# A change to a kernel

A Trainium2 kernel in raw Bass. Each change is traced through the code before it is run; then its result is given, and at the end why.

## The inputs

From the reference program:

~~~python
D_MODEL = 1024
BATCH = 1
SEQ = 1024
DEPTH = 1
D_MIX = D_MODEL
SB_HEAD_DIM = 64
D_SB = D_MIX // 2
SB_HEADS = D_SB // SB_HEAD_DIM
BLOCK_Q = 128
D_LRU = D_MIX // 4
LRU_BLOCKS = 4
LRU_BLOCK = D_LRU // LRU_BLOCKS
LRU_CONV_WIDTH = 4
LRU_C = 8.0
D_CONF = D_MIX // 4
CONF_CONV_WIDTH = 31
D_IN = 3 * D_SB + 2 * D_LRU + 2 * D_CONF
N_GROUPS = 4
EXPERTS_PER_GROUP = 8
N_EXPERTS = N_GROUPS * EXPERTS_PER_GROUP
TOP_K_FINE = 2
D_EXPERT = D_MODEL // 2
MOE_BLOCK = 256
EPS = 1e-6
DEPTH_2 = 2
GRID_W = 64
CTX_LEN = 256
DEEPNORM_ALPHA = (2 * DEPTH_2) ** 0.25
DEEPNORM_BETA = (8 * DEPTH_2) ** -0.25
LN_EPS = 1e-6
N_EVEN = (DEPTH_2 + 1) // 2
N_ODD = DEPTH_2 // 2
GLA_HEADS = 4
GLA_DK = 64
GLA_DV = 128
GLA_QK_W = GLA_HEADS * GLA_DK
GLA_V_W = GLA_HEADS * GLA_DV
GLA_GATE_RANK = 16
GLA_TAU = 16.0
GLA_CHUNK = 64
MLA_HEADS = 8
MLA_NOPE = 64
MLA_ROPE = 32
MLA_V = 64
MLA_Q_RANK = 256
MLA_KV_RANK = 128
MLA_V_W = MLA_HEADS * MLA_V
MLA_SCALE = (MLA_NOPE + MLA_ROPE) ** -0.5
def setup_inputs(seed=0):
    out = dict(first_inputs(seed))
    for name, value in second_inputs(seed + 1).items():
        if name != "x":
            out[name + "_2"] = value
    return out
def setup_inputs(seed=0):
    import zlib
    import numpy as np
    out = dict(_drawn_inputs(seed))
    spreads = {}
    factors = {'k_norm_g': 2.785,
     'lru_ba': 8.0,
     'lru_bx': 6.201,
     'conf_ln_b': 4.255,
     'conf_pw_b': 2.903,
     'ctx_2': 8.0,
     'c_ctx_2': 4.153,
     'ada_b_2': 5.148,
     'gla_b_2': 8.0,
     'gla_norm_g_2': 8.0,
     'mla_q_norm_g_2': 8.0,
     'mla_w_uq_2': 6.905,
     'mla_kv_norm_g_2': 8.0,
     'sgu_b_2': 4.841}
    for name, (base, spread) in spreads.items():
        noise = np.random.default_rng([zlib.crc32(name.encode()), seed]).standard_normal(out[name].shape)
        drawn = base * np.exp(spread * noise) if base else spread * noise
        out[name] = jnp.asarray(drawn.astype(out[name].dtype))
    for name, factor in factors.items():
        out[name] = (out[name] * factor).astype(out[name].dtype)
    return out
~~~

## The kernel

This version passes the check below. Parts that the changes do not touch are left out, as marked.

~~~python
from contextlib import ExitStack
import concourse.bass as bass
from concourse import mybir
F32 = mybir.dt.float32
F32R = mybir.dt.float32r
I32 = mybir.dt.int32
U32 = mybir.dt.uint32
ALU = mybir.AluOpType
ACT = mybir.ActivationFunctionType
AX = mybir.AxisListType.X
ADD, SUB, MUL, MAX, MIN = ALU.add, ALU.subtract, ALU.mult, ALU.max, ALU.min
EPS = 1e-6
# ... lines 13 to 16 left out
    def up(self, *key):
        self.n += self.step
        assert not Signal.settled or self.count[key] == self.n, (self.sem, key)
        self.count[key] = self.n
        return self.sem, self.step
    def at(self, *key):
        return self.sem, self.count[key] if Signal.settled else self.count.get(key, 0)
# ... lines 24 to 26 left out
    def up(self, *key):
        return self.base.up(self.stage, *key)
    def at(self, *key):
        return self.base.at(self.stage, *key)
# ... lines 31 to 42 left out
    def wait_ge(self, sem, value):
        if value > self.had.get(id(sem), 0):
            self.had[id(sem)] = value
            self.e.wait_ge(sem, value)
# ... lines 47 to 51 left out
        self.banks, self.bank, self.before, self.empty = banks, {}, {}, {}
        self.start()
    def start(self):
        self.at, self.held = {}, {}
    def take(self, key, order):
        n = self.at.get(order, 0)
        self.at[order] = n + 1
# ... lines 59 to 61 left out
        self.before[key] = self.held.get(b)
# ... lines 63 to 118 left out
def build(nc, A, out):
    constants_at = {}
    at = 0
# ... lines 122 to 128 left out
    with ctx:
        MEM = ctx.enter_context(nc.sbuf_tensor("mem", [128, 401 * K4 // 2], F32))
# ... lines 131 to 142 left out
        def mem(kb, shape, p=128):
# ... lines 144 to 841 left out
        ITEMS = [(hp, qt) for hp in range(4) for qt in range(8)]
        N_AT = len(ITEMS)
        CHUNK = [(s, c) for s, (hp, qt) in enumerate(ITEMS) for c in range(1 + qt // 4)]
        TURNS = [(s, b) for s, (hp, qt) in enumerate(ITEMS) for b in range(1 + qt // 2)]
# ... lines 846 to 894 left out
        def keys_tensor(p, s):
            hp, qt = ITEMS[s]
            n = 128 * qt + 128
            for c in range(1 + qt // 4):
# ... lines 899 to 902 left out
                for h in range(2):
                    q0 = 64 * h
                    last = mm(p, pss[h][:, 0:w], QK[q0:q0 + 64, hp, 128 * qt:128 * qt + 128],
                              QK[q0:q0 + 64, 4 + hp, 512 * c:512 * c + w], True, True)
                last.then_inc(*at_pe.up("z", k))
        def turn_left_tensor(p, s):
            hp, qt = ITEMS[s]
            p.wait_ge(*at_dve.at("left", s, 1))
            for b in range(1 + qt // 2):
                ps = take_bank(p, 4 + TURNS.index((s, b)) % 2, "t", s, b)
                for kb in range(2 * b, min(2 * b + 2, qt + 1)):
# ... lines 914 to 919 left out
        def weighted_tensor(p, s):
            hp, qt = ITEMS[s]
            g, G = qt // 2, s // 2
# ... lines 923 to 936 left out
        def turn_left_copy(p, s):
            hp, qt = ITEMS[s]
            G = s // 2
            for b in range(1 + qt // 2):
                nk = min(2, qt + 1 - 2 * b)
# ... lines 942 to 948 left out
                p.e.activation(RT[G % 2][:, 2 * b:2 * b + nk, :, 128 * (qt % 2):128 * (qt % 2) + 128],
# ... lines 950 to 980 left out
        def keep_scalar(p, s):
            hp, qt = ITEMS[s]
            n = 128 * qt + 128
            for c in range(1 + qt // 4):
# ... lines 985 to 1021 left out
        def left_vector(p, s):
            hp, qt = ITEMS[s]
            n = 128 * qt + 128
            p.wait_ge(*at_act.at("keep", CHUNK.index((s, qt // 4))))
# ... lines 1026 to 1029 left out
        def weighted_vector(p, s):
            hp, qt = ITEMS[s]
            g, G = qt // 2, s // 2
# ... lines 1033 to 1035 left out
        def attention_pool(p):
            conf_pool(p)
            for s in range(N_AT):
                hp, qt = ITEMS[s]
                v = KP[s % 3][:, :, 128 * qt:128 * qt + 128]
                p.wait_ge(*at_act.at("keep", CHUNK.index((s, qt // 4))))
# ... lines 1042 to 1333 left out
            p.then(p.e.tensor_tensor(o, o, iota, ADD), rt_dve, "at", *key)
# ... lines 1335 to 2101 left out
        gl_pe, gl_act, gl_dve, up_pool = sig("gla_pe"), sig("gla_act"), sig("gla_dve"), sig("up_pool")
# ... lines 2103 to 2120 left out
        def row_mask_pool(p, n):
            p.then(p.e.memset(RM[n], 1.0), up_pool, "rm1", n)
            p.e.memset(RM[n][:, ::64], 0.0).then_inc(*up_pool.up("rm", n))
        def zero_pool(p, u):
            for m in HALVES[u % 2]:
                for hh in range(2):
                    p.e.memset(ATT[u % 2][m][hh], 0.0).then_inc(*up_pool.up("zero", u, m, hh))
# ... lines 2128 to 2231 left out
        def own_sums_vector(p, u):
# ... lines 2233 to 2236 left out
            p.wait_ge(*up_pool.at("rm", u // 2))
# ... lines 2238 to 2559 left out
        def scores_vector(p, u, m):
# ... lines 2561 to 2565 left out
            for hh in range(2):
                p.wait_ge(*up_pool.at("zero", 0 if u == 2 else u, m, hh))
# ... lines 2568 to 2570 left out
        QT, KT, MV = mem(48, [8, 1024], p=96), mem(80, [8, 1280], p=96), mem(122, [10, 512])
# ... lines 2572 to 2575 left out
        UP = [("qr", 0, 0), ("qr", 0, 1), ("rope", 0, 0), ("rope", 0, 1), ("kn", 0, 0), ("qn", 0, 0), ("kn", 1, 0), ("qn", 1, 0),
              ("kn", 2, 0), ("qn", 2, 0), ("qr", 1, 0), ("qr", 1, 1), ("kn", 3, 0), ("qn", 3, 0)] + \
# ... lines 2578 to 2581 left out
        up_pe, up_act, up_dve = [Later(x, "up") for x in (gl_pe, gl_act, gl_dve)]
# ... lines 2583 to 2588 left out
        def up_sync(p):
            p.wait_ge(*ev_pe.at("mg", 3, 768))
            for j in range(2):
                p.e.dma_start(WQN[:, j, :].rearrange("p (h x) -> p h x", h=8), uq[:, j, :, 0:64]).then_inc(*wml_in.up("qn", j))
# ... lines 2593 to 2613 left out
        def up_tensor(p):
# ... lines 2615 to 2623 left out
            for name, a, b in UP:
# ... lines 2625 to 2628 left out
                elif name == "qn":
                    for half in range(2):
                        ps = take(p, "qn", a, half, order=UB)
                        for j in range(2):
                            last = mm(p, ps[:, :], WQN[:, j, 128 * a:128 * a + 128], CQL[:, j, 512 * half:512 * half + 512], j == 0, j == 1)
                        last.then_inc(*up_pe.up("qn", a, half))
# ... lines 2635 to 2652 left out
                p.wait_ge(*mg_out[f % 2].at(f))
        def up_scalar(p):
            gla_read(p)
            lk_there(p)
            p.e.activation(KT[64:96, 0, 0:256], LK[64:96, 0:256], ACT.Copy).then_inc(*up_act.up("kr"))
            for name, a, b in UP:
                if name == "kn":
                    for o, n in CHUNKS:
                        p.wait_ge(*up_pe.at("kn", a, o))
                        p.e.activation(KT[0:64, 2 * a + 1, o:o + n], PB.ps("kn", a, o)[64:128, 0:n], ACT.Copy).then_inc(*up_act.up("kn", a, o))
                elif name == "qn":
                    for half in range(2):
                        p.wait_ge(*up_pe.at("qn", a, half))
                        p.e.activation(QT[0:64, 2 * a + 1, 512 * half:512 * half + 512], PB.ps("qn", a, half)[64:128, :], ACT.Copy
                                       ).then_inc(*up_act.up("qn", a, half))
                elif name == "qr":
                    k = ROPES.index((a, b))
                    p.wait_ge(*up_pe.at("qr", k))
                    if k >= 2:
                        p.wait_ge(*up_dve.at("qt", k - 2))
                    p.e.activation(RQ[k % 2], PB.ps("qr", k), ACT.Copy).then_inc(*up_act.up("qr", k))
                    PB.frees(("qr", k), up_act.at("qr", k))
                elif name == "rope":
                    if a == 0:
                        turned_queries_scalar(p, a, b)
                else:
                    p.wait_ge(*up_pe.at("mv", a))
                    p.e.activation(MV[:, a, :], PB.ps("mv", a), ACT.Copy).then_inc(*up_act.up("mv", a))
                    PB.frees(("mv", a), up_act.at("mv", a))
                first_scalar(p, UP.index((name, a, b)) - 6)
                if UP.index((name, a, b)) == 8:
                    gates_silu_scalar(p)
        def gates_silu_scalar(p):
            p.wait_ge(*mg_back.at())
            for j in range(4):
                p.e.activation(MG[:, j, :], MG[:, j, :], ACT.Silu).then_inc(*up_act.up("mg", j))
            p.e.preload_act_table_set(LN_EXP)
        def turned_queries_scalar(p, a, b):
            k, s0 = ROPES.index((a, b)), slice(512 * b, 512 * b + 512)
            p.wait_ge(*up_dve.at("qr", k))
            for q in (1, 3):
                p.e.activation(QT[64:96, 4 * a + q, s0], RQ[k % 2][32 * q:32 * q + 32, :], ACT.Copy).then_inc(*up_act.up("qt", k, q))
        def up_vector(p):
            gla_read(p)
            p.wait_ge(*rope_in.at())
            for half in range(2):
                s0 = slice(512 * half, 512 * half + 512)
                lk = LK[64:96, 256 + 512 * half:768 + 512 * half]
                ko = KT[64:96, 0, 256 + 512 * half:768 + 512 * half]
                p.wait_ge(*up_pe.at("kr", half))
                if half:
                    p.wait_ge(*up_dve.at("kr", 0))
                p.e.tensor_tensor(RT1[64:96, :], PB.ps("kr", half)[64:96, :], ROP[64:96, 1, s0], MUL).then_inc(*up_dve.up("krs", half))
                PB.frees(("kr", half), up_dve.at("krs", half))
                lk_there(p)
                p.then(p.e.tensor_tensor(ko, lk, ROP[64:96, 0, s0], MUL), up_dve, "krc", half)
                p.e.tensor_tensor(ko, ko, RT1[64:96, :], ADD).then_inc(*up_dve.up("kr", half))
            for name, a, b in UP:
                if name == "kn":
                    for o, n in CHUNKS:
                        p.wait_ge(*up_pe.at("kn", a, o))
                        p.e.tensor_copy(KT[0:64, 2 * a, o:o + n], PB.ps("kn", a, o)[0:64, 0:n]).then_inc(*up_dve.up("kn", a, o))
                        PB.frees(("kn", a, o), up_dve.at("kn", a, o), up_act.at("kn", a, o))
                elif name == "qn":
                    for half in range(2):
                        p.wait_ge(*up_pe.at("qn", a, half))
                        p.e.tensor_copy(QT[0:64, 2 * a, 512 * half:512 * half + 512], PB.ps("qn", a, half)[0:64, :]).then_inc(*up_dve.up("qn", a, half))
                        PB.frees(("qn", a, half), up_dve.at("qn", a, half), up_act.at("qn", a, half))
                elif name == "rope":
                    k, s0 = ROPES.index((a, b)), slice(512 * b, 512 * b + 512)
                    p.wait_ge(*up_pe.at("qp", k))
                    p.wait_ge(*(up_dve.at("qr", k - 1) if k else up_dve.at("kr", 1)))
                    p.e.tensor_tensor(RT1, PB.ps("qp", k), ROP[:, 1, s0], MUL).then_inc(*up_dve.up("qs", k))
                    PB.frees(("qp", k), up_dve.at("qs", k))
                    p.then(p.e.tensor_tensor(RQ[k % 2], RQ[k % 2], ROP[:, 0, s0], MUL), up_dve, "qc", k)
                    p.then(p.e.tensor_tensor(RQ[k % 2], RQ[k % 2], RT1, ADD), up_dve, "qr", k)
                    p.e.tensor_copy(QT[64:96, 4 * a, s0], RQ[k % 2][0:32, :])
                    p.e.tensor_copy(QT[64:96, 4 * a + 2, s0], RQ[k % 2][64:96, :]).then_inc(*up_dve.up("qt", k))
                first_vector(p, UP.index((name, a, b)) - 6)
        def up_pool_copies(p):
# ... lines 2733 to 2740 stand in the diff
        KHI = [[rounded(kb, 1280) for kb in m] for m in ((8, 27), (21, 163))]
        QLO, KLO = [rounded(48 + 4 * h, 1024) for h in range(8)], [rounded(80 + 5 * h, 1280) for h in range(8)]
        PT = [mem(kb, [2, 512]) for kb in (168, 172, 192, 196)]
        SUMS = [mem(142, [2, 512]), mem(44, [2, 512]), mem(184, [2, 512])]
        RSUM = mem(120, [512])
        TOP = small(16)
        STEPS = [(hp, half, i) for hp in range(4) for half in range(2) for i in range(10)]
        ml_pe, ml_act, ml_dve, ml_pool = sig("mla_pe"), sig("mla_act"), sig("mla_dve"), sig("mla_pool")
        SBK, MBK = (0, 1), (5, 6, 7)
        def up_done(p):
            p.wait_ge(*up_pe.at("mv", 9))
# ... lines 2752 to 2758 stand in the diff
                p.wait_ge(*up_act.at("qt", ROPES.index((g, half)), 3))
                p.wait_ge(*up_dve.at("qt", ROPES.index((g, half))))
                p.wait_ge(*up_act.at("qn", hp, half))
                p.wait_ge(*up_dve.at("qn", hp, half))
            for o, n in CHUNKS:
                p.wait_ge(*up_act.at("kn", hp, o))
# ... lines 2765 to 2771 stand in the diff
            elif hp >= 2:
                p.wait_ge(*ml_pe.at("s", 20 * hp - 21, 1))
        def hi_scalar(p, hp, n):
            hd, what = divmod(n, 2)
            h = 2 * hp + hd
            if n == 0:
                pair_there(p, hp)
                hi_free(p, hp)
            if what == 0:
                p.e.activation(KHI[hp % 2][hd][0:96, :], KT[:, h, :], ACT.Copy).then_inc(*ml_act.up("k", h))
            else:
                p.e.activation(QHI[hp % 2][hd][0:96, :], QT[:, h, :], ACT.Copy).then_inc(*ml_act.up("q", h))
        def lo_vector(p, hp, n):
            hd, what = divmod(n, 2)
            h = 2 * hp + hd
            if what == 0:
                p.wait_ge(*ml_act.at("k", h))
                p.e.tensor_tensor(KLO[h][0:96, :], KT[:, h, :], KHI[hp % 2][hd][0:96, :].bitcast(F32), SUB).then_inc(*ml_dve.up("k", h))
            else:
                p.wait_ge(*ml_act.at("q", h))
                p.e.tensor_tensor(QLO[h][0:96, :], QT[:, h, :], QHI[hp % 2][hd][0:96, :].bitcast(F32), SUB).then_inc(*ml_dve.up("q", h))
        def ones_scalar(p, n):
            P, hd = divmod(n, 2)
            p.e.activation(KHI[P][hd][96:97, :], cst("ones")[96:97, 0:1].broadcast_to([1, 1280]), ACT.Copy).then_inc(*ml_act.up("ones", P, hd))
        def item_tensor(p, u, k):
            hp, hd, qt = u // 2, k // 4, 4 * (u % 2) + k % 4
            p.wait_ge(*ml_act.at("k", 2 * hp + hd))
            p.wait_ge(*ml_act.at("q", 2 * hp + hd))
            for q, (o, w) in enumerate(((0, 512), (512, 512), (1024, 256))):
                ps = take_bank(p, MBK[q], "m", u, k, q)
                last = mm(p, ps[:, 0:w], QHI[hp % 2][hd][0:96, 128 * qt:128 * qt + 128], KHI[hp % 2][hd][0:96, o:o + w], True, True)
            last.then_inc(*ml_pe.up("m", u, k))
        def item_vector(p, u, k):
            if k == 0 and u >= 2:
                p.wait_ge(*ml_pe.at("tops", u - 2))
            c = 8 * (u % 2) + k
            p.wait_ge(*ml_pe.at("m", u, k))
            p.e.tensor_reduce(TOP[:, c:c + 1], PSM[:, 5:8, :].rearrange("p a b -> p (a b)")[:, 0:1280], AX, MAX).then_inc(*ml_dve.up("m", u, k))
            for q in range(3):
                PB.frees(("m", u, k, q), ml_dve.at("m", u, k))
        def tops_vector(p, u):
            c = 8 * (u % 2)
            p.wait_ge(*ml_dve.at("m", u, 7))
            p.e.tensor_scalar(TOP[:, c:c + 8], TOP[:, c:c + 8], -1.0, None, MUL).then_inc(*ml_dve.up("tops", u))
        def tops_tensor(p, u):
            ps = take_bank(p, MBK[0], "tops", u)
            p.wait_ge(*ml_dve.at("tops", u))
            for k in range(8):
                c, row = 8 * (u % 2) + k, 64 if k // 4 else 96
                last = mm(p, ps[row:row + 1, 128 * (k % 4):128 * (k % 4) + 128], TOP[:, c:c + 1], cst("ident"), True, True)
            last.then_inc(*ml_pe.up("tops", u))
        def row_vector(p, u):
            p.wait_ge(*ml_pe.at("tops", u))
            p.e.tensor_copy(QHI[u // 2 % 2][0][96:97, 512 * (u % 2):512 * (u % 2) + 512], PB.ps("tops", u)[96:97, :]).then_inc(*ml_dve.up("row", u))
        def row_scalar(p, u):
            p.wait_ge(*ml_pe.at("tops", u))
            p.e.activation(QHI[u // 2 % 2][1][96:97, 512 * (u % 2):512 * (u % 2) + 512], PB.ps("tops", u)[64:65, :], ACT.Copy
                           ).then_inc(*ml_act.up("row", u))
            PB.frees(("tops", u), ml_dve.at("row", u), ml_act.at("row", u))
        def first_tensor(p, n):
            if 1 <= n <= 8:
                item_tensor(p, 0, n - 1)
            if n == 10:
                tops_tensor(p, 0)
        def first_scalar(p, n):
            if n in (0, 2):
                hi_scalar(p, 0, n)
                hi_scalar(p, 0, n + 1)
            if 4 <= n < 6:
                ones_scalar(p, n - 4)
            if n == 12:
                row_scalar(p, 0)
        def first_vector(p, n):
            if n == 0:
                p.wait_ge(*up_pool.at(7))
            if 1 <= n <= 8:
                item_vector(p, 0, n - 1)
            if n == 9:
                tops_vector(p, 0)
                lo_vector(p, 0, 0)
            if n == 10:
                row_vector(p, 0)
            if 11 <= n < 14:
                lo_vector(p, 0, n - 10)
        def beside_tensor(p, t):
            u, k = t // 10 + 1, t % 10
            if u < 8:
                if k < 8:
                    item_tensor(p, u, k)
                if k == 8:
                    tops_tensor(p, u)
        def beside_scalar(p, t):
            hp, k = t // 20 + 1, t % 20
            if t in (11, 13):
                ones_scalar(p, t // 2 - 3)
            if hp < 4:
                if k in (1, 3, 5, 7):
                    hi_scalar(p, hp, k // 2)
            elif t in HI_Y:
                post0.hi_y(p, HI_Y[t])
            elif t in HI_W:
                post0.hi_w(p, HI_W[t])
            if t % 10 == 9 and t < 70:
                row_scalar(p, t // 10 + 1)
        def beside_vector(p, t):
            hp, u, k = t // 20 + 1, t // 10 + 1, t % 10
            if hp < 4 and t % 20 in (2, 4, 6, 8):
                lo_vector(p, hp, t % 20 // 2 - 1)
            if u < 8:
                if k < 8:
                    item_vector(p, u, k)
                if k == 7:
                    tops_vector(p, u)
                if k == 9:
                    row_vector(p, u)
            if t - 1 in HI_Y:
                post0.lo_y(p, HI_Y[t - 1])
            if t - 1 in HI_W:
                post0.lo_w(p, HI_W[t - 1])
        HI_Y = {60: 0, 61: 1, 62: 2, 63: 3, 64: 4, 65: 5, 67: 6}
        HI_W = {69: 0, 71: 1}
        def scores_of_pair(p, t):
            hp, half, i = STEPS[t]
            P, s0, k0 = hp % 2, slice(512 * half, 512 * half + 512), slice(128 * i, 128 * i + 128)
            for hd in range(2):
                h = 2 * hp + hd
                ps = take_bank(p, SBK[hd], "s", t, hd)
                p.wait_ge(*ml_dve.at("k", h))
                p.wait_ge(*ml_dve.at("q", h))
                p.wait_ge(*ml_act.at("ones", P, hd))
                p.wait_ge(*(ml_act if hd else ml_dve).at("row", 2 * hp + half))
                mm(p, ps[:, :], KHI[P][hd][0:97, k0], QHI[P][hd][0:97, s0], True, False)
                mm(p, ps[:, :], KHI[P][hd][0:96, k0], QLO[h][0:96, s0], False, False)
                mm(p, ps[:, :], KLO[h][0:96, k0], QHI[P][hd][0:96, s0], False, True).then_inc(*ml_pe.up("s", t, hd))
        def latent_tensor(p):
            for t in range(len(STEPS) + 6):
                if t < 80:
                    scores_of_pair(p, t)
                    beside_tensor(p, t)
                if t % 2:
                    for k in (t - 3, t - 2):
                        if 0 <= k < 80:
                            values_tensor(p, k)
                    for k in (t - 4, t - 3):
                        if 0 <= k < 80 and STEPS[k][2] in (4, 9):
                            sums_tensor(p, k)
        def values_tensor(p, t):
            hp, half, i = STEPS[t]
            if i == 0:
                take_bank(p, 2 + half, "pv", hp, half)
            ps = PB.ps("pv", hp, half)
            p.wait_ge(*up_act.at("mv", 9))
            for hd in range(2):
                v0 = 64 * (2 * hp + hd)
                p.wait_ge(*ml_act.at("e", t, hd))
                last = mm(p, ps[64 * hd:64 * hd + 64, :], MV[:, i, v0:v0 + 64], PT[t % 4][:, hd, :], i == 0, i == 9)
            last.then_inc(*ml_pe.up("pv", t))
        def buffer(g):
# ... lines 2930 to 3576 left out
~~~

## The check

Each version is built for the chip and then run in the instruction-level simulator with its race detector on. The run must end, and the outputs must be finite and agree with the reference within bounds. A version can fail by a data race, a semaphore race, a deadlock, NaN or inf, wrong values, a read of memory that it has not written, or a refusal by the build. The simulator fills memory that was never written with NaN and refuses most reads of bytes that still belong to an earlier tile. The race detector takes semaphore waits and drains, with what follows from them, as order. Queue order serves between TensorE's matmuls and transposes, except in the row-tile case below; on another engine it does not order a compute instruction's write after an earlier compute instruction's read, whatever the distance. It also counts as data races, when nothing orders them, two engines on one PSUM bank and 32-partition quadrant, reads included; two matmuls from different row tiles of one tiling mode into one bank and quadrant; and two Pool instructions in which different Q7 cores both read or both write the same 16 partitions, the cores being counted from each operand's start partition. A wait on an engine's compute instruction covers its earlier compute instructions. Most reads of SBUF or PSUM bytes last written under another tensor's name are refused, padding included.

## Change 1, to the kernel above

~~~diff
--- before.py
+++ after.py
@@ -2733,8 +2733,13 @@
             gla_read(p)
             p.wait_ge(*up_act.at("kr"))
             p.wait_ge(*up_dve.at("kr", 1))
-            for h in range(1, 8):
+            for h in (1, 7):
                 p.e.tensor_copy(KT[64:96, h, :], KT[64:96, 0, :]).then_inc(*up_pool.up(h))
+            p.wait_ge(*up_dve.at("qt", 1))
+            p.wait_ge(*up_dve.at("qn", 1, 1))
+            p.wait_ge(*up_pool.at(7))
+            for h in range(2, 7):
+                p.e.tensor_copy(KT[64:96, h, :], KT[64:96, 7, :]).then_inc(*up_pool.up(h))
         YM = mem(32, [4, 1024])
         SCALE = 96.0 ** -0.5
         QHI = [[rounded(kb, 1024) for kb in m] for m in ((0, 4), (13, 17))]
@@ -2752,7 +2757,7 @@
             p.wait_ge(*up_act.at("mv", 9))
             p.wait_ge(*up_dve.at("qt", 3))
             p.wait_ge(*up_act.at("qt", 3, 3))
-            p.wait_ge(*up_pool.at(7))
+            p.wait_ge(*up_pool.at(6))
         def pair_there(p, hp):
             g = hp // 2
             for half in range(2):
@@ -2765,7 +2770,7 @@
                 p.wait_ge(*up_dve.at("kn", hp, o))
             p.wait_ge(*up_act.at("kr"))
             p.wait_ge(*up_dve.at("kr", 1))
-            p.wait_ge(*up_pool.at(2 * hp + 1))
+            p.wait_ge(*up_pool.at(6 if hp == 3 else 2 * hp + 1))
         def hi_free(p, hp):
             if hp == 1:
                 up_done(p)
~~~

### Trace

1. The diff, hunk by hunk.
 - `up_pool_copies`: heads 1 and 7 of `KT[64:96]` are copied from head 0. Pool then waits for `up_dve` ("qt",1), `up_dve` ("qn",1,1) and its own count 7, and copies heads 2..6 from head 7. Increment order goes from 1..7 to 1, 7, 2, 3, 4, 5, 6.
 - `up_done`: waits for `up_pool.at(6)` instead of `at(7)`.
 - `pair_there`: hp 3 waits for `at(6)`; hp 0, 1, 2 keep `at(1)`, `at(3)`, `at(5)`.
 - Unchanged but affected: `first_vector` at n == 0 still waits for `up_pool.at(7)`.

2. Counts. With c the count before the copies and step 1, the values are head 1 = c+1, head 7 = c+2, heads 2..6 = c+3..c+7. `up` records the key's count in call order, and `at` looks the key up, so nothing assumes numeric order. Each key is still raised once, so the settled assertion sees the same count on each pass.

3. Does each reader of a head wait far enough?
 - hp 0 reads heads 0 and 1; `at(1)` = c+1 covers head 1.
 - hp 1 reads 2 and 3; `at(3)` = c+4 covers both.
 - hp 2 reads 4 and 5; `at(5)` = c+6 covers both.
 - hp 3 reads 6 and 7; `at(6)` = c+7 covers both. Had it stayed `at(7)`, c+2 would have missed head 6.
 The cached value in `wait_ge` skips only equal or smaller waits. `hi_free` at hp 1 runs `up_done` to c+7, so later ones are already met.

4. New source: head 7 is written by Pool and read by Pool's next copies. The Trainium skill's GPSIMD page says consecutive Pool instructions are no barrier between cores and asks for a completion wait where cores differ. Here source and destination both start at 64 with 32 partitions, so the cores match, and `p.wait_ge(*up_pool.at(7))` gives the completion anyway. Both operands are SBUF fp32, legal for Pool. The five later copies read one source and write distinct heads, on the same cores.

5. Is the vector wait too weak now? `KLO[h]` sits at 80 + 5h KiB, while `KT` starts at 80 KiB with 1280 × 4 = 5 KiB per head, so KLO overwrites KT head by head. `lo_vector(p, 0, 0)` at n == 9 overwrites head 0. Pool reads of head 0 are now only the copies to 1 and 7, at c+1 and c+2. The wait at n == 0 is c+2, hence both reads are over. The copies to 2..6 no longer touch head 0.
 `lo_vector(p, 0, 2)` overwrites head 1; Pool's only access there was its write at c+1, also covered.

6. Who overwrites head 7 while Pool may still read it? Only `KLO[7]`, in `lo_vector` for hp 3, n 2. It waits for `ml_act` ("k",7), issued by ScalarE after `up_done` and `pair_there(3)`, both at c+7. Pool's last read of head 7 is that same copy, so the chain closes. For heads 2..6, KLO[2] likewise waits on ml_act ("k",2), behind `up_done`. The kn copies write partitions 0..63 only, apart from 64..95.

7. Can the new Pool waits form a cycle? In `UP`, rope(0,1) is index 3, kn 1 is 6, qn 1 is 7. VectorE raises ("qt",1) at index 3. After index 6 it calls `first_vector(p, 0)`, waiting for head 7, which Pool raises before its new waits. VectorE then does qn 1 at index 7 and raises ("qn",1,1) before `item_vector(p, 0, 0)`. The qn matmul is needed from TensorE, and its first extra item comes with n == 1, index 7. That item needs ScalarE's k 0 and q 0, and those need only `at(1)`. ROPES is not printed, but `turned_queries_scalar` and qt run k from (a, b), with (0,0) and (0,1) first in UP; even a different index would have to be 2 or 3 to matter. ScalarE at n 0 and 2 works on heads 0 and 1 only. `hi_scalar(p, 1, 0)` comes in `latent_tensor`'s companion stream, t = 1, far later. No edge leads from copies 2..6 back to ("qn",1,1).

8. Keys and first writes. ("qt", 1) and ("qn", 1, 1) are both raised on `up_dve` in `up_vector`. Head 0 at 64..95 is complete after `up_act` "kr" (columns 0..255) and `up_dve` ("kr",1) (columns 256..1279), both waited for before the first copy, so head 7 receives all 1280 finite columns.

9. Values: head 7's rows 64..95 equal head 0's exactly, so heads 2..6 receive the same data. Other users of `up_pool.at(7)` in omitted lines cannot be seen; the printed ones are all accounted for.

10. Weighing: no fault is found. The riskiest new access is Pool's read of head 7 against the later `KLO[7]` overwrite, closed by `p.wait_ge(*up_pool.at(6))` in `up_done`; the kept `at(7)` on VectorE suffices because only copies 1 and 7 read head 0. The version is expected to pass.

Verdict before the run: it passes the check (chance of passing: 92 in 100).

### Result

The version passed the check.

## Why change 1 passed

A near version failed with a data race:

~~~text
RaceCondition: Single-core race (core 0)
WRITE(r108_157) without proper synchronization with prior op READ(mem) which is Pool instruction #182, but this WRITE is only synchronized with Pool instructions through #176.
Prior Instruction I-20003 :  PL TensorCopy out=[dt.float32@mem_set+3314432:[[51328, 32], [1, 1280]]] in=[dt.float32@mem_set+3305472:[[51328, 32], [1, 1280]]]  update:S[up_pool]++1
Current Instruction I-18286 : DVE TensorTensor wait:S[mla_act]>=1 out=[dt.float32r@r108_157_set:[[1280, 96], [1, 1280]]] in=[dt.float32@mem_set+20480:[[51328, 96], [1, 1280]], dt.float32@r104_153_set:[[1280, 96], [1, 1280]]] op=AluOpType.subtract  update:S[mla_dve]++1
~~~

From that version to this one:

~~~diff
--- before.py
+++ after.py
@@ -2734,9 +2734,11 @@
             p.wait_ge(*up_act.at("kr"))
             p.wait_ge(*up_dve.at("kr", 1))
-            for h in range(1, 8):
-                if h == 2:
-                    p.wait_ge(*up_dve.at("qt", 1))
-                    p.wait_ge(*up_dve.at("qn", 1, 1))
+            for h in (1, 7):
                 p.e.tensor_copy(KT[64:96, h, :], KT[64:96, 0, :]).then_inc(*up_pool.up(h))
+            p.wait_ge(*up_dve.at("qt", 1))
+            p.wait_ge(*up_dve.at("qn", 1, 1))
+            p.wait_ge(*up_pool.at(7))
+            for h in range(2, 7):
+                p.e.tensor_copy(KT[64:96, h, :], KT[64:96, 7, :]).then_inc(*up_pool.up(h))
         YM = mem(32, [4, 1024])
         SCALE = 96.0 ** -0.5
@@ -2756,5 +2758,5 @@
             p.wait_ge(*up_dve.at("qt", 3))
             p.wait_ge(*up_act.at("qt", 3, 3))
-            p.wait_ge(*up_pool.at(7))
+            p.wait_ge(*up_pool.at(6))
         def pair_there(p, hp):
             g = hp // 2
@@ -2769,5 +2771,5 @@
             p.wait_ge(*up_act.at("kr"))
             p.wait_ge(*up_dve.at("kr", 1))
-            p.wait_ge(*up_pool.at(2 * hp + 1))
+            p.wait_ge(*up_pool.at(6 if hp == 3 else 2 * hp + 1))
         def hi_free(p, hp):
             if hp == 1:
@@ -2846,4 +2848,6 @@
                 row_scalar(p, 0)
         def first_vector(p, n):
+            if n == 0:
+                p.wait_ge(*up_pool.at(7))
             if 1 <= n <= 8:
                 item_vector(p, 0, n - 1)
~~~

The place most easily broken is `lo_vector(p, 0, 0)`. `KLO[0]` starts at 80 KiB, on top of `KT` head 0, which Pool uses as a copy source. Its `ml_act` wait on ("k", 0) reaches Pool only through `pair_there(0)`, that is up to the head 1 copy.

The near version copied heads 2..7 from head 0 after the vector waits. Its message fits: input offset 3305472 = 64 × 51328 + 20480 is head 0 at partition 64, and the output lies 8960 = 7 × 1280 further, head 7. Pool #182 is that copy, and #176, six earlier, is likely head 1. The VectorE write was ordered only with #176.

Here only the copies to heads 1 and 7 read head 0. `p.wait_ge(*up_pool.at(7))` in `first_vector` at n == 0 covers both before n == 9 writes `KLO[0]`. The copy to head 7 stands before Pool's new waits, so VectorE can meet that wait before it raises ("qn", 1, 1). Heads 2..6 read head 7, whose bytes `KLO[7]` takes only after `up_done` has waited for `up_pool.at(6)`, now the last copy. The deciding rule, from the check's text and the message, is that another engine's write over bytes a Pool compute instruction reads needs semaphore waits or drains, with what follows from them, to order it after that read.

On a chip. No chip run of this version is shown, and a pass in the simulator leaves that open.

The trace in hindsight. The forecast was right. Step 5 decided it: it placed `KLO[0]` on head 0 and found both remaining head 0 readers at or below c+2, the value VectorE waits for. Step 6 closed the same hazard for head 7 at c+7, and step 7 showed that VectorE's n == 0 wait and Pool's wait for ("qn", 1, 1) form no cycle. Step 7 rested partly on `ROPES`, which is left out; the passing run settles that doubt for deadlock, and step 9's doubt about unseen users of `up_pool.at(7)` for the simulator.

To carry over. When Pool copies are delayed or reordered and later buffers alias their source, list the copies that still read each source, and check that the wait before its overwrite covers the last one in issue order and that its count is raised ahead of any Pool wait for something that engine raises only after its own wait.
